# A change to a kernel

A Trainium2 kernel in Tile for eight cores. Each change is traced through the code before it is run; then its result is given, and at the end why.

## The inputs

From the reference program:

~~~python
D_MODEL = 1024
BATCH = 1
SEQ = 256
DEPTH = 2
GRID_W = 64
CTX_LEN = 256
N_MIXERS = 3
D_FF = 2816
N_MOD = 9
EPS = 1e-6
SSD_D_INNER = 2 * D_MODEL
SSD_HEAD_DIM = 64
SSD_N_HEADS = SSD_D_INNER // SSD_HEAD_DIM
SSD_N_GROUPS = 4
SSD_D_STATE = 128
SSD_CONV_W = 5
SSD_CHUNK = 128
SSD_GN = SSD_N_GROUPS * SSD_D_STATE
SSD_CONV_DIM = SSD_D_INNER + 2 * SSD_GN
SSD_IN_DIM = SSD_D_INNER + SSD_CONV_DIM + 2 * SSD_N_HEADS
POOL_WINDOWS = (2, 4, 8, 16)
POOL_GROUPS = 4
POOL_GROUP_DIM = D_MODEL // POOL_GROUPS
HY_ORDER = 2
HY_SHORT_W = 3
HY_EMB_DIM = 33
HY_BANDS = (HY_EMB_DIM - 1) // 2
HY_FILTER_HIDDEN = 64
HY_MAX_DECAY = math.log(1e-2) / 0.3
HY_MIN_DECAY = math.log(1e-2) / 1.5
kernel_name = "hybrid_ssd_pool_hyena_prefix_dit"
~~~

## The kernel

This version passes the check below.

~~~python
import ml_dtypes
import numpy as np
import concourse.bass as bass
from concourse import mybir
BF = mybir.dt.bfloat16
F32 = mybir.dt.float32
ALU = mybir.AluOpType
AF = mybir.ActivationFunctionType
RG = [list(range(8))]
ALL = ("core_a", "core_b", "hbm")
EPS = 1e-6
SYNC = mybir.DependencyInfo(mybir.DependencyClass.Sync, mybir.DependencyReason.DATA)
def input_shard_spec():
    return {
        "ffn_w_gate": (None, None, None, ALL),
        "ffn_w_up": (None, None, None, ALL),
        "ffn_w_down": (None, None, ALL, None),
        "ssd_w_out": (None, ALL, None),
        "ssd_a_log": (None, None, ALL),
        "ssd_dt_bias": (None, None, ALL),
        "ssd_d": (None, ALL),
        "ssd_norm_g": (None, ALL),
        "pool_w": (None, ("core_a", "core_b"), None, "hbm"),
        "pool_b": (None, ("core_a", "core_b"), "hbm"),
        "pool_scale": (None, ALL),
    }
def const_table():
    p = np.arange(128)[:, None]
    f = np.arange(128)[None, :]
    one = np.ones((128, 128))
    t = np.concatenate([p <= f, one, one, p >= f, p > f, p < f, -1e30 * (p > f), -1e30 * (p < f),
                        -1.0 * (p <= f), -1.0 * (p >= f)], axis=1)
    return t.astype(np.float32).astype(ml_dtypes.bfloat16)
def eye_table():
    return np.eye(128).astype(np.float32).astype(ml_dtypes.bfloat16)
def pool_table():
    out = np.zeros((4, 256, 256), np.float64)
    t = np.arange(256)
    r, c = t // 64, t % 64
    for g, w in enumerate((2, 4, 8, 16)):
        hi = lambda v, n: np.minimum(v + (w - w // 2), n)
        lo = lambda v: np.maximum(v - w // 2, 0)
        inr = (r[:, None] >= lo(r)[None]) & (r[:, None] < hi(r, 4)[None])
        inc = (c[:, None] >= lo(c)[None]) & (c[:, None] < hi(c, 64)[None])
        cnt = (hi(r, 4) - lo(r)) * (hi(c, 64) - lo(c))
        out[g] = (inr & inc) / cnt[None] - np.eye(256)
    return out.reshape(4 * 256, 256).astype(np.float32).astype(ml_dtypes.bfloat16)
def kernel(tc, ins, outs):
    with (
        tc.sbuf_pool(name="sb", bufs=1) as sb,
        tc.psum_pool(name="psA", bufs=4) as psA,
        tc.psum_pool(name="psB", bufs=2) as psB,
        tc.psum_pool(name="psC", bufs=2) as psC,
    ):
        body(tc, ins, outs, sb, psA, psB, psC)
def body(tc, ins, outs, sb, psA, psB, psC):
    nc = tc.nc
    V, S, G, PE = nc.vector, nc.scalar, nc.gpsimd, nc.tensor
    out = outs[0]
    def T(name, shape, dt=BF, tag=None, bufs=1):
        return sb.tile(shape, dt, name=name, tag=tag or name, bufs=bufs)
    cnt = [0]
    def P(pool, dt=F32):
        cnt[0] += 1
        return pool.tile([128, 512 if dt == F32 else 1024], dt, name=f"ps{cnt[0]}", tag="ps")
    def load(dst, src, after=None, q=None):
        d = (q or nc.sync).dma_start(out=dst, in_=src)
        if after is not None:
            tc.add_manual_dep(d.ins, after.ins.name, SYNC)
        return d
    def mm(o, l, r, first, last, **kw):
        return PE.matmul(o, lhsT=l, rhs=r, start=first, stop=last, skip_group_check=True, **kw)
    blk = {}
    def open_block(outs):
        blk["cm"] = tc.collective(replica_groups=RG, shared_outs=outs, sems=len(outs))
        blk["cc"], blk["n"] = blk["cm"].__enter__(), 0
    def close_block():
        assert blk["n"] == len(blk["cc"].sems)
        blk["cm"].__exit__(None, None, None)
    def exchange(dst, src, **pat):
        cc, sem = blk["cc"], blk["cc"].sems[blk["n"]]
        blk["n"] += 1
        inc = cc.remote_dma_broadcast_einops(dst, src, remote_sem=sem, **pat)
        cc.wait_inc(sem, inc, acquire=[dst])
        return cc.last_trigger
    def gather(dst, src):
        return exchange(dst, src, repeat="R p f -> S p R f")
    def alltoall(dst, src):
        return exchange(dst, src, rearrange="R p S f -> S p R f")
    def sumsq_payload(x_ap, nt, pay_ss, name):
        nb = nt // 128
        sq = T(name + "q", [128, nt], tag=f"ssq{nt}", bufs=2)
        S.activation(sq[:], x_ap, AF.Square)
        p = P(psC)
        for b in range(nb):
            mm(p[:, b:b + 1], sq[:, b * 128:(b + 1) * 128], onec[:], True, True)
        V.tensor_copy(pay_ss, p[:, 0:nb])
    def rstd_from(ssum, shape, name):
        ms = T(name + "ms", shape, F32)
        V.tensor_scalar(out=ms[:], in0=ssum, scalar1=1.0 / 1024, scalar2=EPS, op0=ALU.mult, op1=ALU.add)
        rs = T(name + "rs", shape, F32)
        G.tensor_tensor(out=rs[:], in0=ms[:], in1=half[:, 0:1].to_broadcast(shape), op=ALU.pow)
        return rs
    def gathered_rstd(xg_, nt, name):
        nb = nt // 128
        ss = T(name + "ss", [128, nb], F32)
        V.tensor_reduce(out=ss[:], in_=xg_[:, :, nt:nt + nb].rearrange("p r b -> p b r"),
                        axis=mybir.AxisListType.X, op=ALU.add)
        return rstd_from(ss[:], [128, nb], name)
    def bcast_R(rs, nt, name):
        q = P(psC)
        for b in range(nt // 128):
            mm(q[:, b * 128:(b + 1) * 128], rs[:, b:b + 1].to_broadcast([128, 128]), identF[:], True, True)
        R = T(name + "R", [128, nt], F32, tag=f"R{nt}", bufs=2)
        V.tensor_copy(R[:], q[:, 0:nt])
        return R
    ET = mybir.EngineType
    order = tc.manual_schedule(engines={ET.PE, ET.Activation, ET.DVE, ET.SP, ET.Pool})
    order.__enter__()
    rowsc = T("rowsc", [16, 128])
    ident_t = T("ident", [128, 128])
    load(rowsc[0:8, :], ins["c"][0].rearrange("(k f) -> k f", k=8))
    load(rowsc[8:16, :], ins["c_ctx"].rearrange("(k f) -> k f", k=8))
    load(ident_t[:], nc.inline_tensor(eye_table(), name="eye_tab")[:, :])
    ident = ident_t[:]
    pid = nc.partition_id()
    grp = pid // 2
    rowsA = T("rowsA", [2, 128])
    rowsC = T("rowsC", [7, 128])
    load(rowsA[:], ins["ada_b"][0, bass.ds(pid * 256, 256)].rearrange("(k f) -> k f", k=2))
    xt = T("xt", [128, 4, 1024], tag="big", bufs=4)
    ad0 = T("ad0", [128, 8, 256], tag="ad0")
    load(ad0[:], ins["ada_w"][0, :, bass.ds(pid * 256, 256)].rearrange("(k p) f -> p k f", p=128), q=nc.scalar)
    load(xt[:, 0:2, :], ins["x"][0].rearrange("(b p) d -> p b d", p=128))
    load(rowsC[0:3, :], ins["ada_b"][0, 2048:5120][bass.ds(pid * 384, 384)].rearrange("(k f) -> k f", k=3))
    load(rowsC[3:7, :], ins["ada_b"][0, 5120:9216][bass.ds(pid * 512, 512)].rearrange("(k f) -> k f", k=4))
    rowsg = T("rowsg", [56, 128])
    load(rowsg[0:48, :], ins["norm_g"].rearrange("l w (k f) -> (l w k) f", k=8))
    load(rowsg[48:56, :], ins["final_g"].rearrange("(k f) -> k f", k=8))
    half = T("half", [128, 1], F32)
    V.memset(half[:], -0.5)
    onec = T("onec", [128, 1])
    V.memset(onec[:], 1.0)
    ebase = T("ebase", [128, 1], F32)
    V.memset(ebase[:], float(np.e))
    warm = T("warm", [128, 256])
    V.memset(warm[:], 0.0)
    def fill(n, pool=None):
        p = P(pool or psC)
        for _ in range(n):
            mm(p[:, 0:256], ident, warm[:], True, True)
    def cols(rows, n, name):
        p = P(psC, BF)
        PE.transpose(p[:, 0:n], rows, ident[0:n, 0:n])
        c = T(name, [128, n], F32)
        V.tensor_copy(c[:], p[:, 0:n])
        return c
    cC = cols(rowsc[:], 16, "cC")
    sc = T("sc", [128, 2, 8])
    S.activation(sc[:].rearrange("p a b -> p (a b)"), cC[:], AF.Silu)
    identF = T("identF", [128, 128], F32)
    V.tensor_copy(identF[:], ident)
    fill(6)
    last_m = [None]
    def ada_blocks(ws, cw_, n, bias, ns, name):
        return ada_bias(ada_mm(ws, cw_, range(n), ns, P(psB if callable(bias) else psC)), n, bias, ns, name)
    def ada_mm(ws, cw_, blocks, ns, p):
        for b in blocks:
            for k in range(8):
                c0 = b * 128
                while c0 < (b + 1) * 128:
                    i, o = divmod(c0, cw_)
                    w = min((b + 1) * 128 - c0, cw_ - o)
                    r0 = c0 - b * 128
                    mm(p[r0:r0 + w, b * ns:(b + 1) * ns], ws[i][:, k, o:o + w], sc[:, 0:ns, k], k == 0, k == 7)
                    c0 += w
        return p
    def ada_bias(p, n, bias, ns, name):
        m = T(name, [128, n, ns], F32)
        bias = bias() if callable(bias) else bias
        last_m[0] = V.tensor_tensor(
            out=m[:], in0=p[:, 0:n * ns].rearrange("p (n s) -> p n s", n=n),
            in1=bias.unsqueeze(2).to_broadcast([128, n, ns]), op=ALU.add)
        return m
    M0 = T("M0", [128, 8, 4], F32)
    M0r = T("M0r", [128, 8, 6], F32)
    M0s = T("M0s", [128, 8, 4], F32)
    u0 = T("u0", [128, 8, 512], tag="big", bufs=4)
    pay_all = T("pay00", [128, 2, 8, 256], tag="big", bufs=4)
    rcv_all = T("rcv00", [128, 2, 8, 256], tag="big", bufs=4)
    xg1 = [T(f"xg1{st}", [128, 8, 258]) for st in range(2)]
    open_block([M0[:], M0r[:], rcv_all[:, 0], rcv_all[:, 1], xg1[0][:], xg1[1][:], M0s[:]])
    m0 = ada_blocks([ad0], 256, 2, lambda: cols(rowsA[:], 2, "bA")[:], 2, "m0")
    gather(M0[:], m0[:].rearrange("p n s -> p (n s)"))
    M0v = M0[:].rearrange("p r (b s) -> p (r b) s", s=2)
    gC = cols(rowsg[:], 56, "gC")
    bC = cols(rowsC[:], 7, "bC")
    wg, wu, wd = {}, {}, {}
    wds = [T(f"wd{i}", [128, 3, 1024]) for i in range(2)]
    for w in wds:
        G.memset(w[0:32, 2, :], 0.0)
    def alloc_ffn(l, i):
        key = (l, i)
        wg[key] = T(f"wg{l}{i}", [128, 8, 352], tag="wg", bufs=2)
        wu[key] = T(f"wu{l}{i}", [128, 8, 352], tag="wu", bufs=2)
        wd[key] = wds[i]
    def load_gate(key, after=None):
        load(wg[key][:], ins["ffn_w_gate"][key[0], key[1]].rearrange("(k p) f -> p k f", p=128), after)
    def load_up(key, after=None):
        load(wu[key][:], ins["ffn_w_up"][key[0], key[1]].rearrange("(k p) f -> p k f", p=128), after)
    def load_down(key, after=None):
        w = wd[key]
        load(w[:, 0:2, :], ins["ffn_w_down"][key[0], key[1], 0:256, :].rearrange("(k p) f -> p k f", p=128), after)
        load(w[32:128, 2, :], ins["ffn_w_down"][key[0], key[1], 256:352, :], after)
    K00, K01, K10, K11 = (0, 0), (0, 1), (1, 0), (1, 1)
    alloc_ffn(0, 0)
    load_gate(K00, last_m[0])
    load(xt[:, 2:4, :], ins["ctx"][0].rearrange("(b p) d -> p b d", p=128))
    load_up(K00)
    ad0r = T("ad0r", [128, 8, 384], tag="ada", bufs=2)
    load(ad0r[:], ins["ada_w"][0, :, 2048:5120][:, bass.ds(pid * 384, 384)].rearrange("(k p) f -> p k f", p=128))
    load_down(K00)
    win = T("win", [128, 8, 776])
    wsrc = ins["ssd_w_in"][0].rearrange("(k p) f -> p k f", p=128)
    dtf = T("dtf", [128, 8, 64])
    cst = T("cst", [128, 10 * 128])
    def load_win1():
        load(win[:, :, 640:768], wsrc[:, :, 4608:5120][:, :, bass.ds(grp * 128, 128)])
        load(dtf[:], wsrc[:, :, 5120:5184])
        load(win[:, :, 512:640], wsrc[:, :, 4096:4608][:, :, bass.ds(grp * 128, 128)])
    def load_win2(after):
        load(win[:, :, 256:512], wsrc[:, :, 2048:4096][:, :, bass.ds(pid * 256, 256)], after)
        load(win[:, :, 0:256], wsrc[:, :, 0:2048][:, :, bass.ds(pid * 256, 256)])
        load(cst[:], nc.inline_tensor(const_table(), name="cst_tab")[:, :])
    load_win1()
    load_win2(None)
    rowsB = T("rowsB", [30, 128])
    cw = ins["ssd_conv_w"][0]
    cb = ins["ssd_conv_b"][0]
    load(rowsB[0:10, :], cw[:, 0:2048][:, bass.ds(pid * 256, 256)].rearrange("t (b f) -> t b f", b=2))
    load(rowsB[10:15, :], cw[:, 2048:2560][:, bass.ds(grp * 128, 128)])
    load(rowsB[15:20, :], cw[:, 2560:3072][:, bass.ds(grp * 128, 128)])
    load(rowsB[20:22, :], cb[0:2048][bass.ds(pid * 256, 256)].rearrange("(b f) -> b f", b=2))
    load(rowsB[22:23, :], cb[2048:2560][bass.ds(grp * 128, 128)].rearrange("(b f) -> b f", b=1))
    load(rowsB[23:24, :], cb[2560:3072][bass.ds(grp * 128, 128)].rearrange("(b f) -> b f", b=1))
    load(rowsB[24:26, :], ins["ssd_norm_g"][0].rearrange("(b f) -> b f", b=2))
    load(rowsB[26:27, :], ins["pool_b"][0])
    load(rowsB[27:28, :], ins["pool_scale"][:, :])
    load(rowsB[28:30, :], ins["ssd_d"][0].rearrange("(a b) -> a b", a=2).unsqueeze(2).to_broadcast([2, 2, 64]))
    alb = T("alb", [128, 2, 8])
    load(alb[:, 0, :], ins["ssd_a_log"][0].rearrange("d h -> (d h)").unsqueeze(0).to_broadcast([128, 8]))
    load(alb[:, 1, :], ins["ssd_dt_bias"][0].rearrange("d h -> (d h)").unsqueeze(0).to_broadcast([128, 8]))
    trif = cst[:, 0:128]
    maskf0 = cst[:, 0:256]
    maskb1 = cst[:, 256:512]
    trib = cst[:, 384:512]
    gt = cst[:, 512:640]
    lt = cst[:, 640:768]
    ones = cst[:, 128:256]
    negl = cst[:, 768:896]
    negu = cst[:, 896:1024]
    mtrif = cst[:, 1024:1152]
    mtrib = cst[:, 1152:1280]
    def gvec(l, w):
        return gC[:, l * 24 + w * 8:l * 24 + w * 8 + 8]
    def scale_vec(mod, g, shape, name):
        s_ = T(name, shape, F32)
        V.scalar_tensor_tensor(out=s_[:], in0=mod, scalar=1.0, in1=g, op0=ALU.add, op1=ALU.mult)
        return s_
    s00 = scale_vec(M0v[:, 8:16, :], gvec(0, 0).unsqueeze(2).to_broadcast([128, 8, 2]), [128, 8, 2], "s00")
    sh00 = T("sh00", [128, 8, 2])
    V.tensor_copy(sh00[:], M0v[:, 0:8, :])
    xss = T("xss", [128, 4], F32)
    def square_sum(b):
        xsq = T(f"xsq{b}", [128, 1024], tag="sq", bufs=2)
        S.activation(xsq[:], xt[:, b, :], AF.Square, accum_out=xss[:, b:b + 1])
    def transposed(st, kh):
        p = P(psB, BF)
        for k in range(4):
            for b in range(2):
                PE.transpose(p[:, (k * 2 + b) * 128:(k * 2 + b + 1) * 128],
                             xt[:, st * 2 + b, (kh * 4 + k) * 128:(kh * 4 + k + 1) * 128], ident)
        for k in range(4):
            kk = kh * 4 + k
            o, i = u0[:, kk, st * 256:(st + 1) * 256], p[:, k * 256:(k + 1) * 256]
            if kh == 0:
                V.tensor_scalar(out=o, in0=i, scalar1=s00[:, kk, st:st + 1], scalar2=None, op0=ALU.mult)
            else:
                S.activation(o, i, AF.Copy, scale=s00[:, kk, st:st + 1])
    square_sum(0)
    transposed(0, 0)
    transposed(0, 1)
    fill(8)
    square_sum(1)
    rs0 = [rstd_from(xss[:, 0:2], [128, 2], "x00")]
    def fcols(m):
        return slice(0, 128) if m == 0 else slice(128, 256) if m == 1 else slice(224, 352)
    def bias_cols(key, sh, ns, name):
        p = P(psC)
        bias_mm(key, sh, ns, p, range(3))
        return bias_out(p, ns, name)
    def bias_mm(key, sh, ns, p, ms):
        for m in ms:
            for i, w in enumerate((wg[key], wu[key])):
                for k in range(8):
                    c = (m * 2 + i) * ns
                    mm(p[:, c:c + ns], w[:, k, fcols(m)], sh[:, k, 0:ns] if ns > 1 else sh[:, k:k + 1], k == 0, k == 7)
    def bias_out(p, ns, name):
        t = T(name, [128, 3, 2, ns], F32)
        V.tensor_copy(t[:], p[:, 0:6 * ns].rearrange("p (m i s) -> p m i s", m=3, i=2))
        return t
    def ffn_down(key, h, nt, pay, engs="VA"):
        per = 512 // nt
        for d0 in range(0, 8, per):
            p = P(psB)
            for d in range(d0, d0 + per):
                for m in range(3):
                    mm(p[:, (d - d0) * nt:(d - d0 + 1) * nt], wd[key][:, m, d * 128:(d + 1) * 128], h[:, m, :], m == 0, m == 2)
            o = pay[:, d0:d0 + per, :]
            i = p[:, 0:per * nt].rearrange("p (d t) -> p d t", d=per)
            if engs[(d0 // per) % len(engs)] == "V":
                V.tensor_copy(o, i)
            else:
                S.activation(o, i, AF.Copy)
    def sum_partials(rcv, nt):
        p = P(psC)
        for r in range(8):
            mm(p[:, 0:nt], ident, rcv[:, r, :], r == 0, r == 7)
        return p
    def local(src, mul, name):
        t = T(name, [128, 1], F32)
        V.tensor_scalar(out=t[:], in0=src[:, bass.ds(pid, 1)], scalar1=mul, scalar2=None, op0=ALU.mult)
        return t
    def gu0(st, w):
        ps = [P(psA), P(psA)]
        for m in range(3):
            for k in range(8):
                mm(ps[m // 2][:, (m % 2) * 256:(m % 2) * 256 + 256], w[:, k, fcols(m)], u0[:, k, st * 256:(st + 1) * 256], k == 0, k == 7)
        return ps
    def tok_scale(ps, R, name, tag):
        t = T(name, [128, 3, 256], tag=tag, bufs=2)
        Rb = R[:].unsqueeze(1).to_broadcast([128, 2, 256])
        V.tensor_tensor(out=t[:, 0:2, :], in0=ps[0][:].rearrange("p (m t) -> p m t", m=2), in1=Rb, op=ALU.mult)
        V.tensor_tensor(out=t[:, 2, :], in0=ps[1][:, 0:256], in1=R[:], op=ALU.mult)
        return t
    def gate_silu(tg, b00, st, m):
        S.activation(tg[:, m, :], tg[:, m, :], AF.Silu, bias=b00[:, m, 0, st:st + 1])
    def up_mul(tu, tg, b00, st, m):
        return V.scalar_tensor_tensor(out=tu[:, m, :], in0=tu[:, m, :], scalar=b00[:, m, 1, st:st + 1], in1=tg[:, m, :],
                               op0=ALU.add, op1=ALU.mult)
    pgx = gu0(0, wg[K00])
    square_sum(2)
    transposed(1, 0)
    transposed(1, 1)
    square_sum(3)
    Rx0 = bcast_R(rs0[0], 256, "x00")
    tgx = tok_scale(pgx, Rx0, "tgx", "tg0")
    b00 = bias_cols(K00, sh00, 2, "b00")
    for m in range(3):
        gate_silu(tgx, b00, 0, m)
    rs0.append(rstd_from(xss[:, 2:4], [128, 2], "x01"))
    m0r = ada_blocks([ad0r], 384, 3, bC[:, 0:3], 2, "m0r")
    gather(M0r[:], m0r[:].rearrange("p n s -> p (n s)"))
    M0q = M0r[:].rearrange("p r (b s) -> p (r b) s", s=2)
    pux = gu0(0, wu[K00])
    tux = tok_scale(pux, Rx0, "tux", "tu0")
    for m in range(3):
        up_mul(tux, tgx, b00, 0, m)
    pgc = gu0(1, wg[K00])
    Rc0 = bcast_R(rs0[1], 256, "x01")
    xl = T("xl", [128, 4, 128])
    V.tensor_copy(xl[:], xt[:, :, bass.ds(pid * 128, 128)])
    tgc = tok_scale(pgc, Rc0, "tgc", "tg0")
    ffn_down(K00, tux, 256, pay_all[:, 0], "A")
    a2a_x = alltoall(rcv_all[:, 0], pay_all[:, 0])
    wout = T("wout", [128, 2, 1024])
    load(wout[:], ins["ssd_w_out"][0].rearrange("(k p) f -> p k f", p=128), a2a_x)
    nA = T("nA", [128, 8], F32)
    G.tensor_tensor(out=nA[:], in0=ebase[:].to_broadcast([128, 8]), in1=alb[:, 0, :], op=ALU.pow)
    for m in range(3):
        gate_silu(tgc, b00, 1, m)
    xr = T("xr", [128, 512], F32)
    p = P(psC, BF)
    for b in range(4):
        PE.transpose(p[:, b * 128:(b + 1) * 128], xl[:, b, :], ident)
    V.tensor_copy(xr[:], p[:, 0:512])
    puc = gu0(1, wu[K00])
    def mod0(j, s_):
        return M0q[:, (j - 2) * 8:(j - 1) * 8, s_]
    g2 = [local(mod0(2, 0), 0.5, "g2x"), local(mod0(2, 1), 0.5, "g2c")]
    s01 = scale_vec(M0q[:, 16:24, :], gvec(0, 1).unsqueeze(2).to_broadcast([128, 8, 2]), [128, 8, 2], "s01")
    s01l = T("s01l", [128, 2], F32)
    V.tensor_copy(s01l[:].unsqueeze(1), s01[:, bass.ds(pid, 1), :])
    sh01 = T("sh01", [128, 8, 2])
    V.tensor_copy(sh01[:], M0q[:, 8:16, :])
    xb1 = T("xb1", [128, 2, 258])
    x1 = T("x1", [128, 512], F32)
    xb_first = []
    def finish_sum(st):
        sl = slice(st * 256, (st + 1) * 256)
        p = sum_partials(rcv_all[:, st], 256)
        V.scalar_tensor_tensor(out=x1[:, sl], in0=p[:, 0:256], scalar=g2[st][:], in1=xr[:, sl], op0=ALU.mult, op1=ALU.add)
        xb_first.append(V.tensor_scalar(out=xb1[:, st, 0:256], in0=x1[:, sl], scalar1=s01l[:, st:st + 1], scalar2=None, op0=ALU.mult))
    def finish_square(st):
        sl = slice(st * 256, (st + 1) * 256)
        sq = T(f"x1s{st}q", [128, 256], tag="ssq256", bufs=2)
        S.activation(sq[:], x1[:, sl], AF.Square)
        return sq
    def finish_gather(st, sq):
        p = P(psC)
        for b in range(2):
            mm(p[:, b:b + 1], sq[:, b * 128:(b + 1) * 128], onec[:], True, True)
        V.tensor_copy(xb1[:, st, 256:258], p[:, 0:2])
        return gather(xg1[st][:], xb1[:, st, :])
    tuc = tok_scale(puc, Rc0, "tuc", "tu0")
    for m in range(2):
        up_mul(tuc, tgc, b00, 1, m)
    finish_sum(0)
    up_mul(tuc, tgc, b00, 1, 2)
    ag_x = finish_gather(0, finish_square(0))
    ad0s = T("ad0s", [128, 8, 512], tag="ada", bufs=2)
    load(ad0s[:], ins["ada_w"][0, :, 5120:9216][:, bass.ds(pid * 512, 512)].rearrange("(k p) f -> p k f", p=128), ag_x)
    bB = cols(rowsB[:], 30, "bB")
    dg = T("dg", [128, 4, 5, 128])
    ddg = T("ddg", [128, 2, 128])
    def diag(o, c):
        V.tensor_scalar(out=o, in0=ident, scalar1=bB[:, c:c + 1], scalar2=None, op0=ALU.mult)
    def build_dg(t):
        for k in range(5):
            diag(dg[:, t, k, :], (k * 2 + t) if t < 2 else (10 + k if t == 2 else 15 + k))
    ffn_down(K00, tuc, 256, pay_all[:, 1], "A")
    a2a_c = alltoall(rcv_all[:, 1], pay_all[:, 1])
    alloc_ffn(0, 1)
    load_gate(K01, a2a_c)
    V.tensor_copy(
        win[:, :, 768:776].rearrange("p k (d h) -> p k d h", d=2),
        dtf[:].rearrange("p k (d h) -> p k d h", d=2)[:, :, :, bass.ds(pid * 4, 4)])
    build_dg(3)
    build_dg(2)
    def mod0s(j):
        return M0t[:, (j - 5) * 8:(j - 4) * 8]
    rsS, RS = [None, None], [None, None]
    dtv = T("dtv", [128, 2, 2, 8], F32)
    dts = T("dts", [128, 2, 2, 8], F32)
    dh = T("dh", [128, 2, 2, 8])
    def stats1(st):
        rsS[st] = gathered_rstd(xg1[st], 256, f"n1{st}")
    def proj(st, off):
        p = P(psA)
        for k in range(8):
            mm(p[:, 0:256], win[:, k, off:off + 128], xg1[st][:, k, 0:256], k == 0, k == 7)
        return p
    def to_vp(t, st, p):
        V.tensor_tensor(out=vp[:, t, st, 2:258], in0=p[:, 0:256], in1=RS[st][:], op=ALU.mult)
    xc = T("xc", [128, 4, 2, 256])
    def conv_mm(t, st):
        p = P(psB)
        for k in range(5):
            mm(p[:, 0:256], dg[:, t, k, :], vp[:, t, st, k:k + 256], k == 0, k == 4)
        return p
    vp = T("vp", [128, 4, 2, 260])
    psW = P(psC)
    def shift_cols(t):
        for k in range(8):
            mm(psW[:, t * 2:t * 2 + 2], win[:, k, t * 128:(t + 1) * 128], sh01[:, k, :], k == 0, k == 7)
    def shift_rows():
        for st in range(2):
            for k in range(8):
                mm(psW[:, 16 + st * 8:24 + st * 8], sh01[:, k, st:st + 1].to_broadcast([128, 128]), win[:, k, 768:776], k == 0, k == 7)
    def dt_cols(st, b):
        return psW[:, 32 + st * 16 + b * 8:40 + st * 16 + b * 8]
    def dt_mm(st):
        for b in range(2):
            for k in range(8):
                mm(dt_cols(st, b), xg1[st][:, k, b * 128:(b + 1) * 128], win[:, k, 768:776], k == 0, k == 7)
    def dt_raw(st):
        for b in range(2):
            V.scalar_tensor_tensor(out=dtv[:, st, b, :], in0=dt_cols(st, b), scalar=rsS[st][:, b:b + 1],
                                   in1=dtb[:, st, :], op0=ALU.mult, op1=ALU.add)
    def conv(t, st, on_act):
        p = conv_mm(t, st)
        th = T(f"th{t}{st}", [128, 256], tag="th", bufs=2)
        S.activation(th[:], p[:, 0:256], AF.Tanh, bias=cbh[:, t, st:st + 1], scale=0.5)
        u = T(f"cu{t}{st}", [128, 256], tag="cu", bufs=2)
        if on_act:
            S.activation(u[:], p[:, 0:256], AF.Identity, bias=cbh[:, t, st:st + 1], scale=0.5)
        else:
            V.tensor_scalar(out=u[:], in0=p[:, 0:256], scalar1=0.5, scalar2=cbh[:, t, st:st + 1], op0=ALU.mult, op1=ALU.add)
        V.scalar_tensor_tensor(out=xc[:, t, st, :], in0=th[:], scalar=1.0, in1=u[:], op0=ALU.add, op1=ALU.mult)
    def conv_x(t):
        p = conv_mm(t, 0)
        S.activation(xc[:, t, 0, :], p[:, 0:256], AF.Silu, bias=cbias[:, t, 0:1])
    stats1(0)
    pC = proj(0, 640)
    for t in range(6):
        shift_cols(t)
    shift_rows()
    RS[0] = bcast_R(rsS[0], 256, "n10")
    to_vp(3, 0, pC)
    pB = proj(0, 512)
    bS = T("bS", [128, 6, 2], F32)
    V.tensor_copy(bS[:], psW[:, 0:12].rearrange("p (t s) -> p t s", t=6))
    wsum = T("wsum", [128, 4], F32)
    V.tensor_reduce(out=wsum[:, 0:2], in_=bB[:, 0:10].rearrange("p (k b) -> p b k", b=2), axis=mybir.AxisListType.X, op=ALU.add)
    V.tensor_reduce(out=wsum[:, 2:4], in_=bB[:, 10:20].rearrange("p (b k) -> p b k", b=2), axis=mybir.AxisListType.X, op=ALU.add)
    cbias = T("cbias", [128, 4, 2], F32)
    V.tensor_tensor(out=cbias[:], in0=bS[:, 2:6, :], in1=wsum[:].unsqueeze(2).to_broadcast([128, 4, 2]), op=ALU.mult)
    V.tensor_tensor(out=cbias[:], in0=cbias[:], in1=bB[:, 20:24].unsqueeze(2).to_broadcast([128, 4, 2]), op=ALU.add)
    for o in (0, 258):
        V.tensor_scalar(out=vp[:, :, :, o:o + 2], in0=bS[:, 2:6, :].unsqueeze(3).to_broadcast([128, 4, 2, 2]),
                        scalar1=-1.0, scalar2=None, op0=ALU.mult)
    cbh = T("cbh", [128, 4, 2], F32)
    V.tensor_scalar(out=cbh[:], in0=cbias[:], scalar1=0.5, scalar2=None, op0=ALU.mult)
    bSh = T("bSh", [128, 2], F32)
    V.tensor_scalar(out=bSh[:], in0=bS[:, 0:2, 0], scalar1=0.5, scalar2=None, op0=ALU.mult)
    to_vp(2, 0, pB)
    build_dg(0)
    finish_sum(1)
    sq1 = finish_square(1)
    px0 = proj(0, 256)
    to_vp(0, 0, px0)
    conv_x(3)
    last_ag = finish_gather(1, sq1)
    m0s = ada_blocks([ad0s], 512, 4, bC[:, 3:7], 1, "m0s")
    m0s_ag = gather(M0s[:], m0s[:, :, 0])
    M0t = M0s[:].rearrange("p r b -> p (r b)")
    close_block()
    M1 = T("M1", [128, 8, 9], F32)
    rcvS = [T(f"rcvS{b}", [128, 8, 129], tag="xgs", bufs=2) for b in range(2)]
    xg = [T(f"xg2{b}", [128, 8, 128], tag="xg", bufs=4) for b in range(2)]
    open_block([M1[:], rcvS[0][:], rcvS[1][:], xg[0][:], xg[1][:]])
    load_up(K01, m0s_ag)
    load_down(K01)
    rowsD = T("rowsD", [9, 128])
    load(rowsD[:], ins["ada_b"][1, bass.ds(pid * 1152, 1152)].rearrange("(k f) -> k f", k=9))
    ad1 = [T(f"ad1{i}", [128, 8, 576], tag="ada", bufs=2) for i in range(2)]
    for i in range(2):
        load(ad1[i][:], ins["ada_w"][1, :, bass.ds(pid * 1152 + i * 576, 576)].rearrange("(k p) f -> p k f", p=128))
    alloc_ffn(1, 0)
    load_gate(K10)
    load_up(K10)
    load_down(K10)
    px1 = proj(0, 384)
    to_vp(1, 0, px1)
    build_dg(1)
    for t in range(2):
        diag(ddg[:, t, :], 28 + t)
    conv_x(2)
    dt_mm(0)
    conv_x(0)
    conv_x(1)
    S.activation(warm[0:1, 0:1], onec[0:1, :], AF.Softplus)
    dtb = T("dtb", [128, 2, 8], F32)
    V.tensor_tensor(out=dtb[:], in0=psW[:, 16:32].rearrange("p (s c) -> p s c", s=2),
                    in1=alb[:, 1, :].unsqueeze(1).to_broadcast([128, 2, 8]), op=ALU.add)
    dt_raw(0)
    stats1(1)
    dt_mm(1)
    dt_raw(1)
    S.activation(dts[:].rearrange("p s b c -> p (s b c)"), dtv[:].rearrange("p s b c -> p (s b c)"), AF.Softplus)
    V.scalar_tensor_tensor(out=dh[:].rearrange("p s b c -> p (s b) c"), in0=dts[:].rearrange("p s b c -> p (s b) c"), scalar=-1.0,
                           in1=nA[:].unsqueeze(1).to_broadcast([128, 4, 8]), op0=ALU.mult, op1=ALU.mult)
    xdt = T("xdt", [128, 2, 2, 256])
    xw = T("xw", [128, 2, 2, 256], tag="xw")
    Bt = T("Bt", [128, 2, 128])
    def token_major(st, b):
        p = P(psC, BF)
        for t in range(2):
            PE.transpose(p[:, t * 128:(t + 1) * 128], xc[:, t, st, b * 128:(b + 1) * 128], ident)
        if st == 1:
            PE.transpose(p[:, 256:384], xc[:, 2, 1, b * 128:(b + 1) * 128], ident)
            S.activation(Bt[:, b, :], p[:, 256:384], AF.Copy)
        wsc = dts[:, 0, b, :] if st == 0 else cw_[:, b, :]
        V.tensor_tensor(
            out=(xdt if st == 0 else xw)[:, b].rearrange("p d (h e) -> p d h e", h=4),
            in0=p[:, 0:256].rearrange("p (h e) -> p h e", h=4).unsqueeze(1).to_broadcast([128, 2, 4, 64]),
            in1=wsc.rearrange("p (d h) -> p d h", d=2).unsqueeze(3).to_broadcast([128, 2, 4, 64]), op=ALU.mult)
    EF0 = T("EF0", [128, 4, 256])
    EF1 = T("EF1", [128, 4, 128])
    EB0 = T("EB0", [128, 4, 128])
    EB1 = T("EB1", [128, 4, 256])
    Ec = T("Ec", [128, 2, 4, 256], tag="ad0")
    def dhb(b, c, n):
        return dh[:, 0, b, c:c + 1].to_broadcast([128, n])
    pcum = {}
    def cum_sums(hp, d):
        p = pcum[hp, d] = P(psA)
        for i in range(2):
            c = d * 4 + hp * 2 + i
            o = i * 256
            mm(p[:, o:o + 256], dhb(d, c, 128), (maskf0, maskb1)[d], i == 0, False)
            ob = slice(o + 128, o + 256) if d == 0 else slice(o, o + 128)
            mm(p[:, ob], dhb(1 - d, c, 128), (trif, trib)[d], False, False)
        S.activation(Ec[:, d, hp * 2:hp * 2 + 2, :], p[:].rearrange("p (a b) -> p a b", a=2), AF.Exp)
    def segments(hp, d, E):
        p = pcum[hp, d]
        for i in range(2):
            c = d * 4 + hp * 2 + i
            o = i * 256
            same = o if d == 0 else o + 128
            mm(p[:, o:o + 256], (mtrif, mtrib)[d], dhb(d, c, 256), False, False)
            mm(p[:, same:same + 128], (negu, negl)[d], ident, False, True)
        S.activation(E[:, hp * 2:hp * 2 + 2, :], p[:].rearrange("p (a b) -> p a b", a=2), AF.Exp)
    def segments_near(d, E):
        p = P(psA)
        for h in range(4):
            o = p[:, h * 128:(h + 1) * 128]
            c = d * 4 + h
            mm(o, dhb(1 - d, c, 128), (trif, trib)[d], True, False)
            mm(o, (mtrif, mtrib)[d], dhb(1 - d, c, 128), False, False)
            mm(o, (negu, negl)[d], ident, False, True)
        S.activation(E[:], p[:].rearrange("p (a b) -> p a b", a=4), AF.Exp)
    def mul_CB(E, h, cb):
        V.tensor_tensor(out=E[:, h, :], in0=E[:, h, :], in1=cb, op=ALU.mult)
    Cs = Ec
    def mul_C(d, h):
        G.tensor_tensor(out=Cs[:, d, h, :], in0=Ec[:, d, h, :], in1=xc[:, 3, 0, :], op=ALU.mult)
    def shift_bf(shift_mod, name):
        sh = T(name + "sh", [128, 8])
        V.tensor_copy(sh[:], shift_mod)
        return sh
    def prep_bias(key, sh, name):
        return bias_cols(key, sh, 1, name + "b")
    def prep_scale(key, scale_mod, g, name, engs="VVVAVVVA"):
        s_ = scale_vec(scale_mod, g, [128, 8], name + "s")
        todo = []
        for k in range(8):
            for i, w in enumerate((wg[key], wu[key])):
                def f(w=w, k=k, e=engs[(k * 2 + i) % len(engs)]):
                    if e == "P":
                        G.tensor_scalar(out=w[:, k, :], in0=w[:, k, :], scalar1=s_[:, k:k + 1], scalar2=None, op0=ALU.mult)
                    elif e == "A":
                        S.activation(w[:, k, :], w[:, k, :], AF.Copy, scale=s_[:, k:k + 1])
                    else:
                        V.tensor_scalar(out=w[:, k, :], in0=w[:, k, :], scalar1=s_[:, k:k + 1], scalar2=None, op0=ALU.mult)
                f.eng = engs[(k * 2 + i) % len(engs)]
                todo.append(f)
        return todo
    def run(todo, n):
        for _ in range(min(n, len(todo))):
            todo.pop(0)()
    sh_01 = shift_bf(mod0s(6), "f01")
    CB = T("CB", [128, 2, 256])
    p = P(psA)
    for b in range(2):
        mm(p[:, b * 256:(b + 1) * 256], xc[:, 2, 0, b * 128:(b + 1) * 128], xc[:, 3, 0, :], True, True)
    S.activation(CB[:], p[:].rearrange("p (b t) -> p b t", b=2), AF.Copy)
    RS[1] = bcast_R(rsS[1], 256, "n11")
    to_vp(2, 1, proj(1, 512))
    cum_sums(0, 0)
    cum_sums(0, 1)
    for b in range(2):
        token_major(0, b)
    to_vp(0, 1, proj(1, 256))
    segments(0, 0, EF0)
    segments(0, 1, EB1)
    for d in range(2):
        for h in range(2):
            mul_C(d, h)
    to_vp(1, 1, proj(1, 384))
    segments_near(0, EF1)
    segments_near(1, EB0)
    cw_ = T("cw_", [128, 2, 8], F32)
    p = P(psC)
    for b in range(2):
        for d in range(2):
            o = p[:, b * 8 + d * 4:b * 8 + d * 4 + 4]
            other = b == d
            mm(o, (gt, lt)[d], dh[:, 1, b, d * 4:d * 4 + 4], True, not other)
            if other:
                mm(o, ones, dh[:, 1, 1 - b, d * 4:d * 4 + 4], False, True)
    S.activation(cw_[:], p[:, 0:16].rearrange("p (b c) -> p b c", b=2), AF.Exp)
    for h in range(2):
        mul_CB(EF0, h, CB[:, 0, :])
        mul_CB(EB1, h, CB[:, 1, :])
    V.tensor_tensor(out=cw_[:], in0=cw_[:], in1=dts[:, 1], op=ALU.mult)
    for t in range(2):
        V.tensor_scalar(out=wout[:, t, :], in0=wout[:, t, :], scalar1=bB[:, 24 + t:25 + t], scalar2=None, op0=ALU.mult)
    cum_sums(1, 0)
    cum_sums(1, 1)
    for h in range(4):
        mul_CB(EF1, h, CB[:, 1, 128:256])
        mul_CB(EB0, h, CB[:, 0, 0:128])
    conv(2, 1, True)
    conv(0, 1, True)
    for d in range(2):
        for h in (2, 3):
            mul_C(d, h)
    segments(1, 0, EF0)
    conv(1, 1, False)
    segments(1, 1, EB1)
    pz = [proj(0, 0), proj(0, 128)]
    for h in (2, 3):
        mul_CB(EF0, h, CB[:, 0, :])
    for b in range(2):
        token_major(1, b)
    for h in (2, 3):
        mul_CB(EB1, h, CB[:, 1, :])
    zr = []
    for t in range(2):
        z = T(f"zr{t}", [128, 256], tag="zr", bufs=2)
        V.tensor_tensor(out=z[:], in0=pz[t][:, 0:256], in1=RS[0][:], op=ALU.mult)
        zr.append(z)
    zt = T("zt", [128, 2, 256])
    for t in range(2):
        th = T(f"zth{t}", [128, 256], tag="th", bufs=2)
        S.activation(th[:], zr[t][:], AF.Tanh, bias=bSh[:, t:t + 1], scale=0.5)
        V.tensor_scalar(out=zr[t][:], in0=zr[t][:], scalar1=0.5, scalar2=bSh[:, t:t + 1], op0=ALU.mult, op1=ALU.add)
        V.scalar_tensor_tensor(out=zt[:, t, :], in0=th[:], scalar=1.0, in1=zr[t][:], op0=ALU.add, op1=ALU.mult)
    gy = T("gy", [128, 2, 256])
    gsq = T("gsq", [128, 2, 256])
    yp = [P(psB), P(psB)]
    pb01 = P(psC)
    for t in range(2):
        if t == 1:
            bias_mm(K01, sh_01, 1, pb01, [0])
        mm(yp[t][:, 0:256], ddg[:, t, :], xc[:, t, 0, :], True, False)
        for i in range(2):
            h = t * 2 + i
            o = yp[t][i * 64:(i + 1) * 64, :]
            hs = slice(h * 64, (h + 1) * 64)
            mm(o[:, 0:256], xdt[:, 0, 0, hs], EF0[:, h, :], False, False)
            mm(o[:, 128:256], xdt[:, 1, 0, hs], EF1[:, h, :], False, False)
            mm(o[:, 0:128], xdt[:, 0, 1, hs], EB0[:, h, :], False, False)
            mm(o[:, 0:256], xdt[:, 1, 1, hs], EB1[:, h, :], False, False)
    bD = cols(rowsD[:], 9, "bD")
    hst = T("hst", [128, 2, 256])
    p = P(psA)
    for d in range(2):
        for b in range(2):
            mm(p[:, d * 256:(d + 1) * 256], Bt[:, b, :], xw[:, b, d, :], b == 0, b == 1)
    S.activation(hst[:], p[:].rearrange("p (d f) -> p d f", d=2), AF.Copy)
    bias_mm(K01, sh_01, 1, pb01, [1, 2])
    br01 = bias_out(pb01, 1, "f01b")
    todo01 = prep_scale(K01, mod0s(7), gvec(0, 2), "f01", "AAAAAVVVVVVVVVVV")
    g5x = local(mod0s(5), 1.0, "g5x")
    g8x = local(mod0s(8), 0.5, "g8x")
    run(todo01, 5)
    for t in range(2):
        for i in range(2):
            h = t * 2 + i
            o = yp[t][i * 64:(i + 1) * 64, :]
            hs = slice(h * 64, (h + 1) * 64)
            mm(o[:, 0:256], hst[:, 0, hs], Cs[:, 0, h, :], False, False)
            mm(o[:, 0:256], hst[:, 1, hs], Cs[:, 1, h, :], False, i == 1)
        V.tensor_tensor(out=gy[:, t, :], in0=yp[t][:, 0:256], in1=zt[:, t, :], op=ALU.mult)
        V.tensor_tensor(out=gsq[:, t, :], in0=gy[:, t, :], in1=gy[:, t, :], op=ALU.mult)
    pm1 = P(psC)
    ada_mm(ad1, 576, range(4), 1, pm1)
    pss = P(psC)
    for b in range(2):
        for t in range(2):
            mm(pss[:, b:b + 1], gsq[:, t, b * 128:(b + 1) * 128], onec[:], t == 0, t == 1)
    for b in range(2):
        pay = T(f"payS{b}", [128, 8, 129], tag=f"xg1{b}")
        V.tensor_copy(pay[:, :, 128], pss[:, b:b + 1].to_broadcast([128, 8]))
        for hf in range(2):
            p = P(psA)
            for t in range(2):
                mm(p[:], gy[:, t, b * 128:(b + 1) * 128], wout[:, t, hf * 512:(hf + 1) * 512], t == 0, t == 1)
            o = pay[:, hf * 4:hf * 4 + 4, 0:128]
            i = p[:].rearrange("p (d t) -> p d t", d=4)
            if hf == 0:
                V.tensor_copy(o, i)
            else:
                S.activation(o, i, AF.Copy)
        alltoall(rcvS[b][:], pay[:])
    ada_mm(ad1, 576, range(4, 9), 1, pm1)
    m1 = ada_bias(pm1, 9, bD[:], 1, "m1")
    gather(M1[:], m1[:, :, 0])
    M1v = M1[:].rearrange("p r b -> p (r b)")
    def mod1(j):
        return M1v[:, j * 8:(j + 1) * 8]
    S.activation(warm[0:1, 0:1], onec[0:1, :], AF.Silu)
    br, mod = {}, {}
    gr, dgS, px2 = [], [], []
    def group_stats(b):
        gms = T(f"gms{b}", [128, 4], F32)
        V.tensor_reduce(out=gms[:], in_=rcvS[b][:, :, 128].rearrange("p (g r) -> p g r", r=2), axis=mybir.AxisListType.X, op=ALU.add)
        V.tensor_scalar(out=gms[:], in0=gms[:], scalar1=1.0 / 512, scalar2=EPS, op0=ALU.mult, op1=ALU.add)
        gr.append(T(f"gr{b}", [128, 4], F32))
        G.tensor_tensor(out=gr[b][:], in0=gms[:], in1=half[:].to_broadcast([128, 4]), op=ALU.pow)
    x2 = T("x2", [128, 256], F32, tag="res", bufs=3)
    xbs = T("xb2", [128, 2, 128])
    def make_dg(b):
        dgS.append(T(f"dgS{b}", [128, 4, 128], tag="sq", bufs=2))
        for g in range(4):
            if g < 3:
                V.tensor_scalar(out=dgS[b][:, g, :], in0=ident, scalar1=gr[b][:, g:g + 1], scalar2=None, op0=ALU.mult)
            else:
                S.activation(dgS[b][:, g, :], ident, AF.Copy, scale=gr[b][:, g:g + 1])
    def sum_S(b):
        sl = slice(b * 128, (b + 1) * 128)
        p = P(psC)
        for r in range(8):
            mm(p[:, 0:128], rcvS[b][:, r, 0:128], dgS[b][:, r // 2, :], r == 0, r == 7)
        last_xb = V.scalar_tensor_tensor(out=xbs[:, b, :], in0=p[:, 0:128], scalar=g5x[:], in1=x1[:, sl], op0=ALU.mult, op1=ALU.add)
        px2.append(p)
        gather(xg[b][:], xbs[:, b, :])
    group_stats(0)
    run(todo01, 16)
    fill(6, psA)
    make_dg(0)
    group_stats(1)
    sum_S(0)
    sh_10 = shift_bf(mod1(0), "f10")
    sh_11 = shift_bf(mod1(6), "f11")
    pb10 = P(psB)
    bias_mm(K10, sh_10, 1, pb10, [0, 1])
    todo = prep_scale(K10, mod1(1), gvec(1, 0), "f10")
    make_dg(1)
    sum_S(1)
    bias_mm(K10, sh_10, 1, pb10, [2])
    br[K10] = bias_out(pb10, 1, "f10b")
    run(todo, 3)
    fill(4, psA)
    for b in range(2):
        sl = slice(b * 128, (b + 1) * 128)
        V.scalar_tensor_tensor(out=x2[:, sl], in0=px2[b][:, 0:128], scalar=g5x[:], in1=x1[:, sl], op0=ALU.mult, op1=ALU.add)
    close_block()
    def ffn_layer(key, xgs, br, gate, res_in, name, sloc=None, gaps=(None, None), early=(None,) * 4):
        res = T(name + "res", [128, 256], F32, tag="res", bufs=3)
        w = 128 if sloc is None else 129
        xb = T(name + "xb", [128, 2, w], tag="xb", bufs=2)
        v3 = lambda a: a.rearrange("p (m t) -> p m t", m=3)
        rcvs = [T(f"{name}rcv{b}", [128, 8, 128], tag="rcv", bufs=2) for b in range(2)]
        outg = [T(f"{name}xg{b}", [128, 8, w], tag="xg" if sloc is None else "xgs", bufs=4 if sloc is None else 2) for b in range(2)]
        open_block([rcvs[0][:], rcvs[1][:], outg[0][:], outg[1][:]])
        sq, pg, pu, rs, tg, tu, hs, Rt = ([None, None] for _ in range(8))
        def grp_mm(pp, w_, m, xg_):
            for k in range(8):
                mm(pp[:, m * 128:(m + 1) * 128], w_[:, k, fcols(m)], xg_[:, k, :], k == 0, k == 7)
        def squares(b):
            sq[b] = T(f"{name}sq{b}", [128, 8, 128], tag="sq", bufs=2)
            V.tensor_tensor(out=sq[b][:, 0:4, :], in0=xgs[b][:, 0:4, :], in1=xgs[b][:, 0:4, :], op=ALU.mult)
            S.activation(sq[b][:, 4:8, :], xgs[b][:, 4:8, :], AF.Square)
        def gu_a(b):
            pg[b], pu[b] = P(psA), P(psA)
            grp_mm(pg[b], wg[key], 0, xgs[b])
            p = P(psC)
            for k in range(8):
                mm(p[:, 0:1], sq[b][:, k, :], onec[:], k == 0, k == 7)
            rs[b] = rstd_from(p[:, 0:1], [128, 1], f"{name}{b}")
            grp_mm(pg[b], wg[key], 1, xgs[b])
            grp_mm(pg[b], wg[key], 2, xgs[b])
        def gu_b(b):
            grp_mm(pu[b], wu[key], 0, xgs[b])
            Rt[b] = bcast_R(rs[b], 128, f"{name}{b}")
            grp_mm(pu[b], wu[key], 1, xgs[b])
            grp_mm(pu[b], wu[key], 2, xgs[b])
        def scale(b):
            Rb = Rt[b][:].unsqueeze(1).to_broadcast([128, 3, 128])
            tg[b] = T(f"{name}tg{b}", [128, 3, 128], tag="tg", bufs=2)
            V.tensor_tensor(out=tg[b][:], in0=v3(pg[b][:, 0:384]), in1=Rb, op=ALU.mult)
            tu[b] = T(f"{name}tu{b}", [128, 3, 128], tag="sg", bufs=2)
            V.tensor_tensor(out=tu[b][:], in0=v3(pu[b][:, 0:384]), in1=Rb, op=ALU.mult)
        def silu(b):
            for m in range(3):
                S.activation(tg[b][:, m, :], tg[b][:, m, :], AF.Silu, bias=br[:, m, 0, :])
        def up(b):
            hs[b] = T(f"{name}h{b}", [128, 3, 128], tag="h", bufs=2)
            for m in range(3):
                V.scalar_tensor_tensor(out=hs[b][:, m, :], in0=tu[b][:, m, :], scalar=br[:, m, 1, :], in1=tg[b][:, m, :], op0=ALU.add, op1=ALU.mult)
        squares(0)
        squares(1)
        if early[0]:
            early[0]()
        gu_a(0)
        if early[1]:
            early[1]()
        gu_b(0)
        scale(0)
        silu(0)
        gu_a(1)
        up(0)
        if early[2]:
            early[2]()
        gu_b(1)
        scale(1)
        silu(1)
        for b in range(2):
            if b == 1:
                up(1)
            pay = T(f"{name}pay{b}", [128, 8, 128], tag="pay", bufs=2)
            ffn_down(key, hs[b], 128, pay)
            alltoall(rcvs[b][:], pay[:])
        if early[3]:
            early[3]()
        for b in range(2):
            sl = slice(b * 128, (b + 1) * 128)
            p = sum_partials(rcvs[b], 128)
            if sloc is None:
                V.scalar_tensor_tensor(out=xb[:, b, :], in0=p[:, 0:128], scalar=gate[:], in1=res_in[:, sl], op0=ALU.mult, op1=ALU.add)
            else:
                V.scalar_tensor_tensor(out=res[:, sl], in0=p[:, 0:128], scalar=gate[:], in1=res_in[:, sl], op0=ALU.mult, op1=ALU.add)
                last = V.tensor_scalar(out=xb[:, b, 0:128], in0=res[:, sl], scalar1=sloc, scalar2=None, op0=ALU.mult)
                sumsq_payload(res[:, sl], 128, xb[:, b, 128:129], f"{name}s{b}")
            gather(outg[b][:], xb[:, b, :])
            if sloc is None:
                last = V.scalar_tensor_tensor(out=res[:, sl], in0=p[:, 0:128], scalar=gate[:], in1=res_in[:, sl], op0=ALU.mult, op1=ALU.add)
            if b == 0 and gaps[0]:
                gaps[0]()
        close_block()
        if gaps[1]:
            gaps[1]()
        if sloc is None:
            fill(14)
        return res, outg, last
    def gap_f01a():
        br[K10] = prep_bias(K10, sh_10, "f10")
        todo.extend(prep_scale(K10, mod1(1), gvec(1, 0), "f10"))
        run(todo, 6)
    def gap_f10a():
        br[K11] = prep_bias(K11, sh_11, "f11")
        todo.extend(prep_scale(K11, mod1(7), gvec(1, 2), "f11"))
        run(todo, 4)
    def mods_1():
        mod["h2"] = local(mod1(2), 0.5, "h2")
        h5 = local(mod1(5), 1.0, "h5")
        mod["h8"] = local(mod1(8), 0.5, "h8")
        s11 = scale_vec(mod1(4), gvec(1, 1), [128, 8], "s11")
        mod["s11l"] = local(s11[:], 1.0, "s11l")
        cs = mod["cs"] = T("cs", [128, 2], F32)
        V.tensor_tensor(out=cs[:, 0:1], in0=bB[:, 27:28], in1=h5[:], op=ALU.mult)
        V.tensor_tensor(out=cs[:, 1:2], in0=cs[:, 0:1], in1=bB[:, 26:27], op=ALU.mult)
    x3, xg, last = ffn_layer(K01, xg, br01, g8x, x2, "f01", None, (None, None), (mods_1, lambda: run(todo, 6), lambda: run(todo, 16), None))
    pw = T("pw", [128, 2, 128])
    load(pw[:], ins["pool_w"][0, 0].rearrange("(k p) f -> p k f", p=128), last)
    pmat = T("pmat", [128, 2, 256])
    load(pmat[:], nc.inline_tensor(pool_table(), name="pool_tab")[bass.ds(grp * 256, 256), :].rearrange("(k p) f -> p k f", p=128))
    alloc_ffn(1, 1)
    load_gate(K11)
    load_up(K11)
    load_down(K11)
    assert not todo
    x4, xg, last = ffn_layer(K10, xg, br[K10], mod["h2"], x3, "f10", mod["s11l"][:], (None, gap_f10a))
    fgl = local(gC[:, 48:56], 1.0, "fgl")
    cs = mod["cs"]
    x4b = T("x4b", [128, 256], F32, tag="res", bufs=3)
    V.tensor_scalar(out=x4b[:], in0=x4[:], scalar1=cs[:, 1:2], scalar2=None, op0=ALU.add)
    fill(8)
    ut = T("ut", [128, 2, 128])
    for b in range(2):
        rs = gathered_rstd(xg[b], 128, f"pl{b}")
        pin = T(f"pin{b}", [128, 2, 128], tag="zr", bufs=2)
        V.tensor_copy(pin[:], xg[b][:, bass.ds(grp * 2, 2), 0:128])
        q = P(psA)
        for k in range(2):
            mm(q[:, 0:128], pin[:, k, :], pw[:, k, :], k == 0, k == 1)
        run(todo, 3)
        V.tensor_scalar(out=ut[:, b, :], in0=q[:, 0:128], scalar1=rs[:], scalar2=None, op0=ALU.mult)
        fill(4)
    p = P(psC)
    for b in range(2):
        mm(p[:, 0:256], ut[:, b, :], pmat[:, b, :], b == 0, b == 1)
    x5 = T("x5", [128, 256], F32, tag="res", bufs=3)
    xb5 = T("xb5", [128, 2, 128])
    xg = [T(f"xg5{b}", [128, 8, 128], tag="xg", bufs=4) for b in range(2)]
    open_block([xg[0][:], xg[1][:]])
    for b in range(2):
        sl = slice(b * 128, (b + 1) * 128)
        V.scalar_tensor_tensor(out=xb5[:, b, :], in0=p[:, sl], scalar=cs[:, 0:1], in1=x4b[:, sl], op0=ALU.mult, op1=ALU.add)
        gather(xg[b][:], xb5[:, b, :])
    close_block()
    run(todo, 16)
    fill(10)
    V.scalar_tensor_tensor(out=x5[:], in0=p[:, 0:256], scalar=cs[:, 0:1], in1=x4b[:], op0=ALU.mult, op1=ALU.add)
    x6, xg, last = ffn_layer(K11, xg, br[K11], mod["h8"], x5, "f11", fgl[:])
    for b in range(2):
        rs = gathered_rstd(xg[b], 128, f"fn{b}")
        ot = T(f"ot{b}", [128, 1024], tag="pay", bufs=2)
        for hf in range(2):
            q = P(psA, BF)
            for k in range(4):
                PE.transpose(q[:, k * 128:(k + 1) * 128], xg[b][:, hf * 4 + k, 0:128], ident)
            if hf == 0:
                V.tensor_scalar(out=ot[:, 0:512], in0=q[:, 0:512], scalar1=rs[:], scalar2=None, op0=ALU.mult)
                nc.sync.dma_start(out=out[0, b * 128:(b + 1) * 128, 0:512], in_=ot[:, 0:512])
            else:
                S.activation(ot[:, 512:1024], q[:, 0:512], AF.Copy, scale=rs[:])
        nc.scalar.dma_start(out=out[0, b * 128:(b + 1) * 128, 512:1024], in_=ot[:, 512:1024])
    order.__exit__(None, None, None)
~~~

## The check

Each version is built for the chip and then run in the instruction-level simulator with its race detector on. The run must end, and the outputs must be finite and agree with the reference within bounds. A version can fail by a data race, a semaphore race, a deadlock, NaN or inf, wrong values, a read of memory that it has not written, or a refusal by the build. The simulator fills memory that was never written with NaN and refuses most reads of bytes that still belong to an earlier tile. Tile gives a tile its slot at its first write; tiles of one tag take their slots in the order in which the code first writes them, while other ready work may be reordered; a deadlock over slots is found when the kernel is built. The race detector takes semaphore waits and drains, with what follows from them, as order. Queue order serves between TensorE's matmuls and transposes, except in the row-tile case below; on another engine it does not order a compute instruction's write after an earlier compute instruction's read, whatever the distance. It also counts as data races, when nothing orders them, two engines on one PSUM bank and 32-partition quadrant, reads included; two matmuls from different row tiles of one tiling mode into one bank and quadrant; and two Pool instructions in which different Q7 cores both read or both write the same 16 partitions, the cores being counted from each operand's start partition. A wait on an engine's compute instruction covers its earlier compute instructions. Most reads of SBUF or PSUM bytes last written under another tensor's name are refused, padding included.

## Change 1, to the kernel above

~~~diff
--- before.py
+++ after.py
@@ -305,9 +305,12 @@
                 for k in range(8):
                     c = (m * 2 + i) * ns
                     mm(p[:, c:c + ns], w[:, k, fcols(m)], sh[:, k, 0:ns] if ns > 1 else sh[:, k:k + 1], k == 0, k == 7)
-    def bias_out(p, ns, name):
+    def bias_out(p, ns, name, on_act=False):
         t = T(name, [128, 3, 2, ns], F32)
-        V.tensor_copy(t[:], p[:, 0:6 * ns].rearrange("p (m i s) -> p m i s", m=3, i=2))
+        if on_act:
+            S.activation(t[:], p[:, 0:6 * ns].rearrange("p (m i s) -> p m i s", m=3, i=2), AF.Copy)
+        else:
+            V.tensor_copy(t[:], p[:, 0:6 * ns].rearrange("p (m i s) -> p m i s", m=3, i=2))
         return t
     def ffn_down(key, h, nt, pay, engs="VA"):
         per = 512 // nt
@@ -640,6 +643,9 @@
         for _ in range(min(n, len(todo))):
             todo.pop(0)()
     sh_01 = shift_bf(mod0s(6), "f01")
+    todo01 = prep_scale(K01, mod0s(7), gvec(0, 2), "f01", "AAAAAAVVVVVVVVVV")
+    g5x = local(mod0s(5), 1.0, "g5x")
+    g8x = local(mod0s(8), 0.5, "g8x")
     CB = T("CB", [128, 2, 256])
     p = P(psA)
     for b in range(2):
@@ -731,11 +737,8 @@
             mm(p[:, d * 256:(d + 1) * 256], Bt[:, b, :], xw[:, b, d, :], b == 0, b == 1)
     S.activation(hst[:], p[:].rearrange("p (d f) -> p d f", d=2), AF.Copy)
     bias_mm(K01, sh_01, 1, pb01, [1, 2])
-    br01 = bias_out(pb01, 1, "f01b")
-    todo01 = prep_scale(K01, mod0s(7), gvec(0, 2), "f01", "AAAAAVVVVVVVVVVV")
-    g5x = local(mod0s(5), 1.0, "g5x")
-    g8x = local(mod0s(8), 0.5, "g8x")
-    run(todo01, 5)
+    br01 = bias_out(pb01, 1, "f01b", True)
+    run(todo01, 6)
     for t in range(2):
         for i in range(2):
             h = t * 2 + i
@@ -765,12 +768,8 @@
             else:
                 S.activation(o, i, AF.Copy)
         alltoall(rcvS[b][:], pay[:])
+        run(todo01, (2, 3)[b])
     ada_mm(ad1, 576, range(4, 9), 1, pm1)
-    m1 = ada_bias(pm1, 9, bD[:], 1, "m1")
-    gather(M1[:], m1[:, :, 0])
-    M1v = M1[:].rearrange("p r b -> p (r b)")
-    def mod1(j):
-        return M1v[:, j * 8:(j + 1) * 8]
     S.activation(warm[0:1, 0:1], onec[0:1, :], AF.Silu)
     br, mod = {}, {}
     gr, dgS, px2 = [], [], []
@@ -798,21 +797,24 @@
         px2.append(p)
         gather(xg[b][:], xbs[:, b, :])
     group_stats(0)
+    run(todo01, 1)
+    m1 = ada_bias(pm1, 9, bD[:], 1, "m1")
+    gather(M1[:], m1[:, :, 0])
+    M1v = M1[:].rearrange("p r b -> p (r b)")
+    def mod1(j):
+        return M1v[:, j * 8:(j + 1) * 8]
+    fill(4, psA)
     run(todo01, 16)
-    fill(6, psA)
     make_dg(0)
     group_stats(1)
     sum_S(0)
-    sh_10 = shift_bf(mod1(0), "f10")
-    sh_11 = shift_bf(mod1(6), "f11")
-    pb10 = P(psB)
-    bias_mm(K10, sh_10, 1, pb10, [0, 1])
-    todo = prep_scale(K10, mod1(1), gvec(1, 0), "f10")
     make_dg(1)
     sum_S(1)
-    bias_mm(K10, sh_10, 1, pb10, [2])
-    br[K10] = bias_out(pb10, 1, "f10b")
-    run(todo, 3)
+    sh_10 = shift_bf(mod1(0), "f10")
+    todo = prep_scale(K10, mod1(1), gvec(1, 0), "f10")
+    br[K10] = prep_bias(K10, sh_10, "f10")
+    run(todo, 4)
+    sh_11 = shift_bf(mod1(6), "f11")
     fill(4, psA)
     for b in range(2):
         sl = slice(b * 128, (b + 1) * 128)
~~~

### Trace

1. Hunks in order.
- `bias_out` gains `on_act`. The copy from PSUM to `t` may go to ScalarE.
- After `sh_01`: `todo01 = prep_scale(...)` with a 16-letter engine string, plus `g5x` and `g8x`, now come before `CB`.
- After `hst`: those three lines go, `br01` is copied on ScalarE, and `run(todo01, 6)` replaces 5.
- In the payload loop: `run(todo01, (2, 3)[b])` is added. `m1`, `gather(M1...)`, `M1v` and `mod1` leave that place.
- After `group_stats(0)`: `run(todo01, 1)`, then the moved `m1` block, then `fill(4, psA)` and the rest of `todo01`. The two `sum_S` calls lose the work between them. `pb10 = P(psB)` and its split `bias_mm` go, and `prep_bias(K10, sh_10, "f10")` replaces them. `run(todo, 4)` replaces 3, and `sh_11` comes later.

2. ScalarE copy. `S.activation(t[:], p[:, 0:6 * ns].rearrange(...), AF.Copy)` reads fp32 PSUM and writes fp32 SBUF `[128, 3, 2, 1]`. The Trainium skill's PSUM page lets ScalarE read PSUM at any dtype, so the operand is legal. The bank is `pb01`, written by PE matmuls through `bias_mm(K01, sh_01, 1, pb01, [1, 2])`. The copy depends on the same tile, so Tile orders it. Closed.

3. Earlier `prep_scale`. Are its inputs written? `mod0s(7)` and `mod0s(5)` slice `M0t`, a view of `M0s`. `sh_01 = shift_bf(mod0s(6), "f01")`, one line above, reads the same gathered tile, and its `gather` was issued before the first block closed, with `acquire=[dst]`. `gC` was written at the start. Only `scale_vec` issues at that point; the sixteen scalings are closures over `wg[K01]` and `wu[K01]`, which `alloc_ffn(0, 1)` had filled in. The names are fine.

4. Counting `todo01`. The indices are k*2+i, 16 closures in all: 0 to 5 are "A", 6 to 15 are "V". `run(todo01, 6)` takes the six ScalarE ones. The loop takes 2 at b=0 (6, 7) and 3 at b=1 (8, 9, 10). `run(todo01, 1)` takes 11, and `run(todo01, 16)` takes 12 to 15. All 16 run once, before `ffn_layer(K01, ...)`. Could a scaling overwrite a weight that `bias_mm` has yet to read? `bias_mm` for m=0 precedes, and `bias_mm(K01, sh_01, 1, pb01, [1, 2])` stands directly above `br01`, so every unscaled read comes first in the code and the write-after-read is tracked on the tiles.

5. Semaphores of the block. `open_block([M1[:], rcvS[0][:], rcvS[1][:], xg[0][:], xg[1][:]])` gives five sems, and `exchange` takes `sems[blk["n"]]`. Before: `rcvS0` 0, `rcvS1` 1, `M1` 2, `xg0` 3, `xg1` 4. After: the two `alltoall` calls still come first, then the moved `gather(M1[:], ...)`, then the ones inside `sum_S(0)` and `sum_S(1)`. The assignment is the same, and the count of 5 satisfies `assert blk["n"] == len(blk["cc"].sems)`.

6. Does the moved `m1` make a cross-core wait? VectorE now executes `group_stats(0)`, which reads `rcvS[0]`, before `ada_bias`. The data in `rcvS[0]` comes from peers' first `alltoall`, which does not depend on `M1`. No cycle there. `mod1` is defined before its first use at `sh_10`.

7. psC slots, `bufs=2`, one tag "ps", one bank each. Around the moved part the order of first writes is `pb01`, the `cols` tile of `bD`, `pm1`, `pss`, then the two `sum_S` tiles. `pm1` is now held longer: its last reader is `ada_bias(pm1, 9, bD[:], 1, "m1")`. Does any psC tile come in between? `fill(4, psA)` names psA, the payload loop uses `P(psA)`, `group_stats` uses none and `make_dg` none. `pss` is last read by the `pay[:, :, 128]` copies. So after `m1` both slots are free, `pss`'s and `pm1`'s, for `sum_S(0)` and `sum_S(1)`. Closed up to here.

8. The next psC tile. In `sum_S`, `p = P(psC)` is followed by `px2.append(p)`, and the tile is read again far below: `V.scalar_tensor_tensor(out=x2[:, sl], in0=px2[b][:, 0:128], ...)`. So after `sum_S(1)` both psC slots are held: `px2[0]` in one, `px2[1]` in the other, until the `x2` loop. What runs before that loop? `sh_10`, `prep_scale` (VectorE only), then `br[K10] = prep_bias(K10, sh_10, "f10")`. `prep_bias` returns `bias_cols(key, sh, 1, name + "b")`, and `bias_cols` begins `p = P(psC)`. That is a third psC tile. The old code took `pb10 = P(psB)`, a pool not held here, so it had no such need.

9. Following the wait. The first matmul of `bias_mm` into the new tile needs a slot, so it waits for `px2[0]` to be released. The release depends on every accessor of `px2[0]`, the last being the `x2` operation for b=0 on VectorE. Before it in VectorE's code order stands `bias_out(p, ns, name)` with `on_act=False`: `V.tensor_copy(t[:], p[:, 0:6 * ns]...)`, which reads the new tile and so waits for those same matmuls. PE waits for VectorE's `x2`, which stands behind a copy that waits for PE.

10. Could VectorE's `x2` be taken ahead of the copy? Its inputs `px2[0]`, `g5x` and `x1` are ready. But the whole body runs under `tc.manual_schedule(engines={ET.PE, ET.Activation, ET.DVE, ET.SP, ET.Pool})`, entered near the start and left at the end, which names DVE and PE among the engines whose order is the code's. So the copy stays in front. The four VectorE or ScalarE scalings of `run(todo, 4)` stand between as well and write weights that the blocked matmuls still have to read. The cycle has no way out.

11. Remaining places. `todo` holds 16; 4 run here, 6 and up to 16 run in the `early` callbacks of f01, so `assert not todo` holds. `sh_11` is written before `gap_f10a` needs it. Dropping `pb10` only frees psB.

12. Forecast. The moves of `m1`, `todo01` and the ScalarE copy close cleanly. The fault is certain rather than possible: a third live psC tile in a pool of two, whose release lies behind its own reader on VectorE. A slot deadlock is found when the kernel is built, so it would be met before any value is computed.

Verdict before the run: it deadlocks (chance of passing: 4 in 100).

### Result

The version deadlocked.

~~~text
concourse.bass_interp.DeadlockException: Deadlock detected!
Tile ps84_1499 (needed by I-1500, InstMatmult from kernel.py::72) is waiting for a slot of tag 'ps' of pool 'psC' (bufs=2); all of that tag's slots are held by ps82_1466, ps83_1483.
If the tiles on a line above must be live at the same time, raise bufs= for their tag or give some of them another tag.
Core 0, ins I-1501, InstMatmult from kernel.py::72 deadlocked waiting for instruction I-1500, InstMatmult from kernel.py::72 to start in instruction I-1501
Core 0, ins I-1502, InstMatmult from kernel.py::72 deadlocked waiting for instruction I-1501, InstMatmult from kernel.py::72 to start in instruction I-1502
Core 0, ins I-1509, InstMatmult from kernel.py::72 deadlocked waiting for instruction I-1507, InstMatmult from concourse/kernels/
~~~

## Why change 1 failed

Another version passed the same check. Against the failing version (the hunks that bear on the fault; 2 others are left out):

~~~diff
--- before.py
+++ after.py
@@ -803,19 +803,19 @@
     M1v = M1[:].rearrange("p r b -> p (r b)")
     def mod1(j):
         return M1v[:, j * 8:(j + 1) * 8]
-    fill(4, psA)
+    fill(5, psA)
     run(todo01, 16)
     make_dg(0)
     group_stats(1)
+    sh_10 = shift_bf(mod1(0), "f10")
     sum_S(0)
+    pb10 = P(psB)
+    bias_mm(K10, sh_10, 1, pb10, [0, 1])
     make_dg(1)
     sum_S(1)
-    sh_10 = shift_bf(mod1(0), "f10")
-    todo = prep_scale(K10, mod1(1), gvec(1, 0), "f10")
-    br[K10] = prep_bias(K10, sh_10, "f10")
-    run(todo, 4)
-    sh_11 = shift_bf(mod1(6), "f11")
-    fill(4, psA)
+    bias_mm(K10, sh_10, 1, pb10, [2])
+    br[K10] = bias_out(pb10, 1, "f10b")
+    fill(3, psA)
     for b in range(2):
         sl = slice(b * 128, (b + 1) * 128)
         V.scalar_tensor_tensor(out=x2[:, sl], in0=px2[b][:, 0:128], scalar=g5x[:], in1=x1[:, sl], op0=ALU.mult, op1=ALU.add)
~~~

The message says `ps84_1499` waits for a slot of tag 'ps' in `psC` (bufs=2), and both slots are held by `ps82_1466` and `ps83_1483`. The counter in `P` gives the names: counted through the code, calls 82 and 83 are the two `sum_S` tiles, and call 84 is the one in `bias_cols`. Each is made by `p = P(psC)`, kept by `px2.append(p)` and read again only in the later loop `in0=px2[b][:, 0:128]`. Between `sum_S(1)` and that loop the change puts `br[K10] = prep_bias(K10, sh_10, "f10")`. That calls `bias_cols`, whose first line is `p = P(psC)`: a third tile where two slots exist.

The new tile's first matmul waits for the release of `px2[0]`, hence for the `x2` operation. On VectorE that operation stands behind `bias_out`'s `V.tensor_copy`, which reads the new tile and so waits for the matmuls. `tc.manual_schedule` names both PE and DVE, so the order in the code is kept and the cycle is closed. The rule is the tag's slot count, stated in the message and in the pool's `bufs=2`.

The repair's `pb10 = P(psB)` with `bias_mm(K10, sh_10, 1, pb10, ...)` and `bias_out(pb10, 1, "f10b")` takes the bias out of `psC`. It removes the cycle, a cure and not a silencing. The kernel before the change was protected by the same `pb10` lines.

On a chip. The build stops while the instructions are being ordered, so no program exists and nothing reaches a chip.

The trace in hindsight. The forecast was right, by the right cause. Step 8 decided it, by counting `px2[0]` and `px2[1]` as holders of both `psC` slots; steps 9 and 10 closed the cycle through `bias_out` and `manual_schedule`.

Step 10's "four VectorE or ScalarE scalings of `run(todo, 4)`" are, with `engs="VVVAVVVA"`, three on VectorE and one on ScalarE, so only three of them stand on VectorE before `x2`. The conclusion does not need them. Step 1 overstates in "The two `sum_S` calls lose the work between them": `make_dg(1)` still stands between them.

The result confirms the slot doubt. It settles nothing about the values, races and run-time waits of steps 2 to 6, since the build stopped first; for those the moves rest on the code. The printed lines of the passing version show `M1v` and `mod1` still in their new place; whether the earlier `prep_scale` and the ScalarE copy remain is not shown there.

To carry over. When a change moves a helper that allocates a PSUM tile, list the tiles of its tag in that pool still to be read later in the code, and compare their count with `bufs`. Under a manual schedule, check whether the reader that would free a slot stands behind the new tile's own reader.
